# A change to a kernel

A Trainium2 kernel in Tile for eight cores. Each change is traced through the code before it is run; then its result is given, and at the end why.

## The inputs

From the reference program:

~~~python
D_MODEL = 1024
BATCH = 1
SEQ = 1024
DEPTH = 2
GRID_W = 64
CTX_LEN = 256
HEAD_DIM = 64
N_Q_HEADS = 16
N_KV_HEADS = 4
Q_PER_KV = N_Q_HEADS // N_KV_HEADS
D_ATTN = N_Q_HEADS * HEAD_DIM
D_KV = N_KV_HEADS * HEAD_DIM
D_LRU = D_MODEL
LRU_BLOCKS = 16
LRU_BLOCK = D_LRU // LRU_BLOCKS
CONV_W = 4
CONV_PAD_LEFT = 2
LRU_C = 8.0
ROPE_THETA = 10000.0
Q_BLOCK = 128
EPS = 1e-6
D_IN = 2 * D_ATTN + 2 * D_KV + 2 * D_LRU + 2 * D_MODEL
kernel_name = "hybrid_gqa_rglru_dit_trunk"
_drawn_inputs = setup_float32
def setup_float32(seed: int = 0) -> dict:
    key = jax.random.key(0)
    ks = jax.random.split(key, 20)
    def nrm(k, shape, s):
        return jax.random.normal(k, shape, jnp.float32) * s
    a0 = jax.random.uniform(ks[14], (DEPTH, 2, D_LRU), jnp.float32, minval=0.9, maxval=0.999)
    return {
        "x": nrm(ks[0], (BATCH, SEQ, D_MODEL), 1.0),
        "c": nrm(ks[1], (BATCH, D_MODEL), 1.0),
        "ctx": nrm(ks[2], (BATCH, CTX_LEN, D_MODEL), 1.0),
        "c_ctx": nrm(ks[3], (D_MODEL,), 1.0),
        "norm_g": 1.0 + nrm(ks[4], (DEPTH, D_MODEL), 0.05),
        "w_mod": nrm(ks[5], (DEPTH, D_MODEL, 3 * D_MODEL), 0.5 * D_MODEL ** -0.5),
        "b_mod": nrm(ks[6], (DEPTH, 3 * D_MODEL), 0.01),
        "w_in": nrm(ks[7], (DEPTH, D_MODEL, D_IN), D_MODEL ** -0.5),
        "q_norm_g": 1.0 + nrm(ks[8], (DEPTH, HEAD_DIM), 0.05),
        "k_norm_g": 1.0 + nrm(ks[9], (DEPTH, HEAD_DIM), 0.05),
        "conv_w": nrm(ks[10], (DEPTH, CONV_W, D_LRU), CONV_W ** -0.5),
        "conv_b": nrm(ks[11], (DEPTH, D_LRU), 0.01),
        "lru_gate_w": nrm(ks[12], (DEPTH, 2, 2, LRU_BLOCKS, LRU_BLOCK, LRU_BLOCK), LRU_BLOCK ** -0.5),
        "lru_gate_b": nrm(ks[13], (DEPTH, 2, 2, D_LRU), 0.01),
        "lru_lambda": jnp.log(a0) - jnp.log1p(-a0),
        "w_a_out": nrm(ks[15], (DEPTH, D_ATTN, D_MODEL), D_ATTN ** -0.5),
        "w_b_out": nrm(ks[16], (DEPTH, D_LRU, D_MODEL), D_LRU ** -0.5),
        "w_out": nrm(ks[17], (DEPTH, D_MODEL, D_MODEL), D_MODEL ** -0.5),
    }
def setup_float32(seed=0):
    import zlib
    import numpy as np
    out = dict(_drawn_inputs(seed))
    spreads = {}
    factors = {'ctx': 6.576,
     'c_ctx': 3.161,
     'norm_g': 3.872,
     'b_mod': 5.01,
     'q_norm_g': 8.0,
     'k_norm_g': 8.0,
     'conv_b': 8.0,
     'lru_gate_b': 8.0}
    for name, (base, spread) in spreads.items():
        noise = np.random.default_rng([zlib.crc32(name.encode()), seed]).standard_normal(out[name].shape)
        drawn = base * np.exp(spread * noise) if base else spread * noise
        out[name] = __import__('jax').numpy.asarray(drawn.astype(out[name].dtype))
    for name, factor in factors.items():
        out[name] = (out[name] * factor).astype(out[name].dtype)
    return out
def setup_inputs():
    return {k: jnp.asarray(v).astype(jnp.bfloat16) for k, v in setup_float32(0).items()}
~~~

## The kernel

This version passes the check below.

~~~python
import numpy as np
import concourse.bass as bass
from concourse import mybir
AF = mybir.ActivationFunctionType
OP = mybir.AluOpType
AX = mybir.AxisListType
F32 = mybir.dt.float32
F16 = mybir.dt.float16
BF = mybir.dt.bfloat16
I32 = mybir.dt.int32
G8 = [list(range(8))]
EPS = 1e-6
def input_shard_spec():
    ax = ("core_a", "core_b", "hbm")
    return {"x": (None, ax, None), "ctx": (None, ax, None)}
def _rope_tables():
    freqs = 10000.0 ** (-np.arange(16, dtype=np.float64) / 16)
    p = np.arange(128)
    tab = np.zeros((128, 8, 2, 32), np.float32)
    for t in range(8):
        rows = 2 * (2 * (t % 4) + p // 64) + t // 4
        cols = p % 64
        ang = np.concatenate([rows[:, None] * freqs, cols[:, None] * freqs], 1)
        tab[:, t, 0] = np.cos(ang)
        tab[:, t, 1] = np.sin(ang)
    return tab.reshape(128, 512)
def kernel(tc, ins, outs):
    nc = tc.nc
    pid = nc.sync.partition_id()
    kvh = pid // 2
    V, S, P, T = nc.vector, nc.scalar, nc.gpsimd, nc.tensor
    def after(inst, dep):
        tc.add_manual_dep(
            inst.ins, dep.ins.name,
            mybir.DependencyInfo(mybir.DependencyClass.Sync, mybir.DependencyReason.DATA),
            reason="keep the exchange ahead of the bulk load",
        )
    id32_d = nc.inline_tensor(np.eye(128, dtype=np.float32), name="id32c")
    rope_d = nc.inline_tensor(_rope_tables(), name="ropec")
    from contextlib import ExitStack
    from itertools import islice
    with ExitStack() as st:
        sb = st.enter_context(tc.sbuf_pool(name="sb", bufs=1))
        sb3 = st.enter_context(tc.sbuf_pool(name="sb3", bufs=3))
        sb2 = st.enter_context(tc.sbuf_pool(name="sb2", bufs=2))
        ps_1 = st.enter_context(tc.psum_pool(name="ps_1", bufs=3))
        ps_2 = st.enter_context(tc.psum_pool(name="ps_2", bufs=2))
        ps_p = st.enter_context(tc.psum_pool(name="ps_p", bufs=3))
        ps_t = ps_1
        sbp = st.enter_context(tc.sbuf_pool(name="sbp", bufs=6))
        def wv(*streams):
            live = [[g, n, 0] for g, n in streams]
            while live:
                x = min(live, key=lambda e: (e[2] + 0.5) / e[1])
                x[2] += 1
                if next(x[0], x) is x:
                    live.remove(x)
                else:
                    yield
        def weave(*streams):
            for _ in wv(*streams):
                pass
        def pj():
            return ps_p.tile([128, 512], F32, name="pj", tag="pj")
        def s1t():
            return ps_1.tile([128, 512], F32, name="s1", tag="s1")
        def s2t():
            return ps_2.tile([128, 2, 256], F32, name="s2", tag="s2")
        csl = bass.ds(pid * 128, 128)
        prc = sb.tile([16, 128], BF, name="prc")
        pra = sb.tile([22, 128], BF, name="pra")
        prb = sb.tile([22, 128], BF, name="prb")
        id32 = sb.tile([128, 128], F32, name="id32")
        id16 = sb.tile([128, 128], F16, name="id16")
        idb = sb.tile([128, 128], BF, name="idb")
        xin = sb.tile([128, 1024], BF, name="xin", tag="zsB")
        cin = sb.tile([32, 1024], BF, name="cin", tag="zaB")
        wmod = [sb.tile([128, 8, 3, 128], BF, name=f"wmod{l}", tag="tr" if l == 0 else "gmt") for l in range(2)]
        rope = sb.tile([128, 8, 2, 32], F32, name="rope")
        gqk = sb.tile([128, 2, 2, 64], F32, name="gqk")
        gqkb = sb.tile([128, 2, 2, 64], BF, name="gqkb")
        def load_wmod(l):
            wm = ins["w_mod"][l].rearrange("(k p) c -> p k c", p=128)
            return [nc.sync.dma_start(out=wmod[l][:, :, t, :], in_=wm[:, :, bass.ds(pid * 128 + t * 1024, 128)]) for t in range(3)]
        warm = sb.tile([128, 1], F32, name="warm")
        V.memset(warm[:], 0.0)
        S.activation(warm[:], warm[:], AF.Tanh)
        nc.scalar.dma_start(out=xin[:], in_=ins["x"][0])
        nc.scalar.dma_start(out=cin[:], in_=ins["ctx"][0])
        nc.scalar.dma_start(out=id32[:], in_=id32_d[:, :])
        load_wmod(0)
        nc.scalar.dma_start(out=prc[0:8, :], in_=ins["c"][0].rearrange("(k p) -> k p", p=128))
        nc.scalar.dma_start(out=prc[8:16, :], in_=ins["c_ctx"].rearrange("(k p) -> k p", p=128))
        nc.sync.dma_start(out=pra[16:22, :], in_=ins["b_mod"].rearrange("l (t c) -> (l t) c", t=3)[:, csl])
        nc.sync.dma_start(out=pra[0:16, :], in_=ins["norm_g"].rearrange("l (k p) -> (l k) p", p=128))
        def load_cols(l, dep1=None, dep2=None):
            wi = ins["w_in"][l].rearrange("(k p) c -> p k c", p=128)
            wt = sb.tile([128, 8, 384], BF, name="wt")
            wu = sb.tile([128, 8, 256], BF, name="wu")
            def ld(dst, src, dep=None):
                i = nc.sync.dma_start(out=dst, in_=src)
                if dep is not None:
                    after(i, dep)
            ld(wt[:, :, 64:128], wi[:, :, bass.ds(kvh * 64 + 1024, 64)], dep2)
            ld(wt[:, :, 0:64], wi[:, :, bass.ds(kvh * 64 + 1280, 64)], dep2)
            def rest():
                ld(wt[:, :, 128:256], wi[:, :, bass.ds(pid * 128, 128)], dep2)
                ld(wt[:, :, 256:384], wi[:, :, bass.ds(pid * 128 + 1536, 128)], dep2)
            def rest2(dep2):
                ld(wu[:, :, 0:128], wi[:, :, bass.ds(pid * 128 + 2560, 128)], dep2)
                ld(wu[:, :, 128:256], wi[:, :, bass.ds(pid * 128 + 3584, 128)], dep2)
            if dep1 is None:
                rest()
            if l:
                rest2(dep2)
            return wt, wu, rest2
        def load_big(l, deps, mid=None):
            wi = ins["w_in"][l].rearrange("(k p) c -> p k c", p=128)
            ws = []
            for src, dep in zip((wi[:, :, 4608:5632], wi[:, :, 5632:6656],
                        ins["w_b_out"][l].rearrange("(k p) c -> p k c", p=128),
                        ins["w_a_out"][l].rearrange("(k p) c -> p k c", p=128),
                        ins["w_out"][l].rearrange("(k p) c -> p k c", p=128)), deps):
                w = sb3.tile([128, 8, 1024], BF, name="big")
                after(nc.sync.dma_start(out=w[:], in_=src), dep)
                ws.append(w)
                if mid is not None and len(ws) == 3:
                    mid()
            return ws
        cols = load_cols(0, dep1=True, dep2=None)
        nc.sync.dma_start(out=prb[0:8, :], in_=ins["conv_w"].rearrange("l j c -> (l j) c")[:, csl])
        nc.sync.dma_start(out=prb[8:10, :], in_=ins["conv_b"][:, csl])
        nc.sync.dma_start(out=prb[10:18, :], in_=ins["lru_gate_b"].rearrange("l d g c -> (l d g) c")[:, csl])
        nc.sync.dma_start(out=prb[18:22, :], in_=ins["lru_lambda"].rearrange("l d c -> (l d) c")[:, csl])
        nc.sync.dma_start(out=rope[:], in_=rope_d[:, :].rearrange("p (t s f) -> p t s f", t=8, s=2))
        nc.sync.dma_start(out=gqkb[:, 0, :, :], in_=ins["k_norm_g"][:, :].partition_broadcast(128))
        nc.sync.dma_start(out=gqkb[:, 1, :, :], in_=ins["q_norm_g"][:, :].partition_broadcast(128))
        def newton(y, x, shape, tag):
            c = 0.703952253
            t = sb.tile(shape, F32, name=tag)
            V.tensor_scalar(out=t[:].bitcast(I32), in0=x.bitcast(I32), scalar1=1, scalar2=None, op0=OP.arith_shift_right)
            V.tensor_scalar(out=y.bitcast(I32), in0=t[:].bitcast(I32), scalar1=-1.0, scalar2=1595932665.0, op0=OP.mult, op1=OP.add)
            for m, a in ((-1.0, 2.38924456), (-0.5 * c * c * c, 1.5 * c)):
                V.tensor_tensor(out=t[:], in0=y, in1=y, op=OP.mult)
                V.scalar_tensor_tensor(out=t[:], in0=t[:], scalar=m, in1=x, op0=OP.mult, op1=OP.mult)
                V.scalar_tensor_tensor(out=y, in0=t[:], scalar=a, in1=y, op0=OP.add, op1=OP.mult)
        ones = sb.tile([128, 128], BF, name="ones")
        xT = sb.tile([128, 8, 160], F32, name="xT0")
        xsq = sb.tile([128, 8, 160], BF, name="xsq", tag="w")
        rb = sb.tile([128, 160], F32, name="rb", tag="sga")
        xv = sb.tile([128, 160], F32, name="xv", tag="kaT")
        pa = sb.tile([128, 38], F32, name="pa")
        modall = [sb.tile([128, 8, 3, 2], F32, name=f"modall{l}") for l in range(2)]
        s4 = sb.tile([128, 8, 2, 2], F16, name="s4")
        Gm, Sh, Gt = [], [], []
        def rsqrt_norm(xsq):
            p = s1t()
            for k in range(8):
                T.matmul(p[:, 0:160], lhsT=ones[:], rhs=xsq[:, k, :], start=k == 0, stop=k == 7)
            V.tensor_scalar(out=xv[:], in0=p[:, 0:160], scalar1=1.0 / 1024, scalar2=EPS, op0=OP.mult, op1=OP.add)
            newton(rb[:], xv[:], [128, 160], "kr")
        def times_rb(out, x):
            for eng, a, b in ((V, 0, 2), (P, 6, 8), (V, 2, 4), (V, 4, 6)):
                eng.tensor_tensor(out=out[:, a:b, :], in0=x[:, a:b, :], in1=rb[:].unsqueeze(1).to_broadcast([128, b - a, 160]), op=OP.mult)
        def mod_mm(l):
            mp = pj()
            for t in range(3):
                for k in range(8):
                    T.matmul(mp[:, t * 4:t * 4 + 4], lhsT=wmod[l][:, k, t, :], rhs=s4[:, k, :, :], start=k == 0, stop=k == 7)
            ms = sb.tile([128, 3, 2], F32, name=f"ms{l}")
            V.tensor_reduce(out=ms[:], in_=mp[:, 0:12].rearrange("p (t c h) -> p t c h", t=3, c=2), op=OP.add, axis=AX.X)
            V.tensor_tensor(out=ms[:], in0=ms[:], in1=pa[:, 32 + 3 * l:35 + 3 * l].unsqueeze(2).to_broadcast([128, 3, 2]), op=OP.add)
            return ms
        def mod_gather(l, ms):
            with tc.collective(replica_groups=G8, shared_outs=[modall[l][:]], sems=1) as cc:
                inc = cc.remote_dma_broadcast_einops(modall[l][:], ms[:], remote_sem=cc.sems[0], repeat="R p t c -> S p R t c")
                trig = cc.last_trigger
                cc.wait_inc(cc.sems[0], inc, acquire=[modall[l][:]])
            return trig
        def mod_use(l):
            g = sb.tile([128, 8, 2], F32, name=f"gm{l}")
            V.scalar_tensor_tensor(out=g[:], in0=modall[l][:, :, 1, :], scalar=1.0, in1=pa[:, 16 + 8 * l:24 + 8 * l].unsqueeze(2).to_broadcast([128, 8, 2]), op0=OP.add, op1=OP.mult)
            Gm.append(g)
            Sh.append(modall[l][:, :, 0, :])
        def mod_gate(l):
            gt = sb.tile([128, 8, 2], F32, name=f"gt{l}")
            V.tensor_scalar(out=gt[:], in0=modall[l][:, :, 2, :], scalar1=0.25, scalar2=None, op0=OP.mult)
            Gt.append(gt)
        def bc32(ap):
            return ap.unsqueeze(2).to_broadcast([128, 8, 32])
        def send_h(Hown, hf):
            w = Hown.shape[2]
            hall = sb.tile([128, 8, 8, w], F16, name=f"hall{hf}", tag=f"hall{hf}")
            with tc.collective(replica_groups=G8, shared_outs=[hall[:]], sems=1) as cc:
                inc = cc.remote_dma_broadcast_einops(hall[:], Hown[:], remote_sem=cc.sems[0], repeat="R p k f -> S p R k f")
                trig = cc.last_trigger
                cc.wait_inc(cc.sems[0], inc, acquire=[hall[:]])
            return hall, trig
        ET = mybir.EngineType
        order = {ET.PE, ET.DVE, ET.Activation}
        with tc.manual_schedule(engines=order):
            V.memset(ones[:], 1.0)
            V.tensor_copy(idb[:], id32[:])
            xq = [ps_1.tile([128, 1024], BF, name="xq", tag="s1") for _ in range(2)]
            for k in range(8):
                o = xq[k // 4][:, (k % 4) * 192:(k % 4 + 1) * 192]
                T.transpose(o.rearrange("p (h f) -> p h f", h=2)[:, :, 0:64], xin[:, k * 128:(k + 1) * 128], idb[:])
                T.transpose(o[:, 64:96], cin[:, k * 128:(k + 1) * 128], idb[0:32, 0:32])
            xqv = [x[:, 0:768].rearrange("p (k f) -> p k f", k=4)[:, :, 0:160] for x in xq]
            S.activation(xsq[:, 0:4, :], xqv[0], AF.Square)
            V.tensor_copy(xT[:, 4:8, :], xqv[1])
            S.activation(xsq[:, 4:8, :], xqv[1], AF.Square)
            V.tensor_copy(xT[:, 0:4, :], xqv[0])
            pa_ps = ps_t.tile([128, 1024], BF, name="tp", tag="s1")
            T.transpose(pa_ps[:, 0:16], prc[:, :], idb[0:16, 0:16])
            V.tensor_copy(pa[:, 0:16], pa_ps[:, 0:16])
            ct = sb.tile([128, 16], F32, name="ct")
            S.activation(ct[:], pa[:, 0:16], AF.Tanh, scale=0.5)
            cs = sb.tile([128, 16], F32, name="cs")
            V.scalar_tensor_tensor(out=cs[:], in0=ct[:], scalar=1.0, in1=pa[:, 0:16], op0=OP.add, op1=OP.mult)
            V.tensor_scalar(out=cs[:], in0=cs[:], scalar1=0.5, scalar2=None, op0=OP.mult)
            csv = cs[:].rearrange("p (c k) -> p k c", c=2)
            V.tensor_copy(s4[:, :, :, 0], csv)
            V.tensor_tensor(out=s4[:, :, :, 1], in0=csv, in1=s4[:, :, :, 0], op=OP.subtract)
            rsqrt_norm(xsq)
            pa_ps = ps_t.tile([128, 1024], BF, name="tp", tag="s1")
            T.transpose(pa_ps[:, 0:22], pra[:, :], idb[0:22, 0:22])
            V.tensor_copy(pa[:, 16:38], pa_ps[:, 0:22])
            ms0 = mod_mm(0)
            xn = sb.tile([128, 8, 160], F32, name="xn", tag="m1")
            times_rb(xn, xT)
        mtrig = mod_gather(0, ms0)
        with tc.manual_schedule(engines=order):
            mod_use(0)
            hA = sb.tile([128, 8, 96], F16, name="hA")
            hB = sb.tile([128, 8, 64], F16, name="hB")
            hc_t = sb.tile([128, 8, 32], F32, name="hc_t")
            P.tensor_tensor(out=hc_t[:], in0=xn[:, :, 64:96], in1=bc32(Gm[0][:, :, 1]), op=OP.mult)
            P.tensor_tensor(out=hA[:, :, 64:96], in0=hc_t[:], in1=bc32(Sh[0][:, :, 1]), op=OP.add)
            for h_, a in ((hA, 0), (hB, 96)):
                for k in range(8):
                    if k < 5:
                        h_last = V.tensor_scalar(out=h_[:, k, 0:64], in0=xn[:, k, a:a + 64], scalar1=Gm[0][:, k, 0:1], scalar2=Sh[0][:, k, 0:1], op0=OP.mult, op1=OP.add)
                    else:
                        S.activation(h_[:, k, 0:64], xn[:, k, a:a + 64], AF.Identity, scale=Gm[0][:, k, 0:1], bias=Sh[0][:, k, 0:1])
        hallA, trig = send_h(hA, 0)
        hallB, trig = send_h(hB, 1)
        V.tensor_copy(id16[:], id32[:])
        mod_gate(0)
        for dst, src in ((cols[0][:, :, 128:256], 0), (cols[0][:, :, 256:384], 1536)):
            after(nc.sync.dma_start(out=dst, in_=ins["w_in"][0].rearrange("(k p) c -> p k c", p=128)[:, :, bass.ds(pid * 128 + src, 128)]), trig)
        cols[2](trig)
        lg = sb.tile([128, 8, 128], BF, name="lg")
        V.memset(lg[:], 0.0)
        for b in range(2):
            after(nc.sync.dma_start(out=lg[b * 64:b * 64 + 64, :, b * 64:b * 64 + 64], in_=ins["lru_gate_w"].rearrange("l d g h i j -> h i (l d g) j")[bass.ds(pid * 2 + b, 1)][0]), trig)
        big = load_big(0, [trig] * 5, lambda: [after(i, trig) for i in load_wmod(1)])
        after(V.tensor_copy(gqk[:], gqkb[:]), h_last)
        V.tensor_scalar(out=gqk[:, 1, :, :], in0=gqk[:, 1, :, :], scalar1=0.125, scalar2=None, op0=OP.mult)
        def tables(l, eng, eng2, dep=None):
            def aft(i):
                if dep is not None:
                    after(i, dep)
            A = sb.tile([128, 9, 2, 64], F32, name="tabA")
            B = sb.tile([128, 8, 2, 64], F32, name="tabB")
            ng = sb.tile([128, 2, 64], F32, name="ng")
            aft(eng.tensor_scalar(out=ng[:], in0=gqk[:, :, l, :], scalar1=-1.0, scalar2=0.0, op0=OP.mult, op1=OP.add))
            aft(eng.tensor_copy(A[:, 8, :, :], gqk[:, :, l, :]))
            for w in range(2):
                g = gqk[:, w, l, :]
                for hf in range(2):
                    cc_ = rope[:, :, 0, hf * 16:hf * 16 + 16]
                    sn_ = rope[:, :, 1, hf * 16:hf * 16 + 16]
                    for s in range(2):
                        o = hf * 32 + s * 16
                        op_ = hf * 32 + (1 - s) * 16
                        gp = (ng[:, w, :] if s == 0 else g)[:, op_:op_ + 16]
                        aft(eng.tensor_tensor(out=A[:, 0:8, w, o:o + 16], in0=cc_, in1=g[:, o:o + 16].unsqueeze(1).to_broadcast([128, 8, 16]), op=OP.mult))
                        aft(eng2.tensor_tensor(out=B[:, :, w, o:o + 16], in0=sn_, in1=gp.unsqueeze(1).to_broadcast([128, 8, 16]), op=OP.mult))
            return A, B
        tab = tables(0, V, P)
        upad = sb.tile([128, 1286], F16, name="upad")
        for a, b in ((0, 2), (258, 261), (1285, 1286)):
            V.memset(upad[:, a:b], 0.0)
        V.memset(upad[:, 772:773], 0.0)
        vaug = sb.tile([128, 10, 65], F16, name="vaug")
        V.memset(vaug[:, :, 64:65], 1.0)
        kat = sb.tile([128, 10, 128], F16, name="kat")
        V.memset(kat[:, :, 127:128], 1.0)
        pb_ps = ps_t.tile([128, 1024], BF, name="tp", tag="s1")
        T.transpose(pb_ps[:, 0:22], prb[:, :], idb[0:22, 0:22])
        pb = sb.tile([128, 22], F32, name="pb")
        after(V.tensor_copy(pb[:], pb_ps[:, 0:22]), h_last)
        dconv = sb.tile([128, 8, 128], F16, name="dconv")
        for q in range(8):
            P.tensor_scalar(out=dconv[:, q, :], in0=id16[:], scalar1=pb[:, q:q + 1], scalar2=0.0, op0=OP.mult, op1=OP.add)
        lam = pb[:, 18:22]
        spa = sb.tile([128, 4], F32, name="spa")
        spb = sb.tile([128, 4], F32, name="spb")
        spc = sb.tile([128, 3, 4], F32, name="spc")
        S.activation(spa[:], lam, AF.Abs)
        S.activation(spa[:], spa[:], AF.Exp, scale=-1.0)
        S.activation(spa[:], spa[:], AF.Ln, bias=1.0)
        S.activation(warm[:], spa[:, 0:1], AF.Tanh)
        V.tensor_scalar(out=spb[:], in0=lam, scalar1=-1.0, scalar2=0.0, op0=OP.mult, op1=OP.max)
        V.tensor_tensor(out=spa[:], in0=spa[:], in1=spb[:], op=OP.add)
        V.tensor_scalar(out=spc[:, 0, :], in0=spa[:], scalar1=-4.0, scalar2=None, op0=OP.mult)
        V.tensor_scalar(out=spc[:, 1, :], in0=spa[:], scalar1=2.0, scalar2=None, op0=OP.mult)
        hgb = sb.tile([128, 8], F32, name="hgb")
        V.tensor_scalar(out=hgb[:], in0=pb[:, 10:18], scalar1=0.5, scalar2=None, op0=OP.mult)
        for l in range(2):
            last = l == 1
            tabA, tabB = tab
            wt, wu = cols[0], cols[1]
            nA = 64 if last else 96
            n = nA + 64
            i0 = 2 if last else 0
            hcx = sb.tile([128, 8, 256], F16, name="hcx", tag="w")
            V.tensor_copy(hcx[:].rearrange("p k (r f) -> p k r f", r=8), hallA[:, :, :, 64:96].rearrange("p r k f -> p k r f"))
            def htile(i, k):
                if i < 2:
                    return hcx[:, k, i * 128:(i + 1) * 128]
                return hk[(i - 2) // 4][:, k, (i - 2) % 4 * 128:(i - 2) % 4 * 128 + 128]
            hk = {}
            def relay(hf):
                hk[hf] = t = sb.tile([128, 8, 512], F16, name=f"hk{hf}", tag=("tr", "a")[hf])
                src = (hallA, hallB)[hf]
                for k in (0, 4):
                    V.tensor_copy(t[:, k:k + 4, :].rearrange("p k (r f) -> p k r f", r=8), src[:, :, k:k + 4, 0:64].rearrange("p r k f -> p k r f"))
            def hchunk(cn, k):
                return hcx[:, k, :] if cn == 0 else (hallA, hallB)[cn - 1][:, :, k, 0:64]
            def halfview(ap, cn):
                return ap.rearrange("p (r h f) -> p r h f", r=8, h=2)[:, :, cn - 1, :]
            ssk = sb.tile([128, 10], F32, name="ssk")
            kr = sb.tile([128, 10, 64], F32, name="kr")
            rvk = sb.tile([128, 10], F32, name="rvk")
            rk = sb.tile([128, 10], F32, name="rk")
            kaT = sb.tile([128, 1280], F16, name="kaT")
            def tpt(pool=ps_1, tag="s1"):
                return pool.tile([128, 1024], F16, name="tp", tag=tag)
            def kvproj(tl):
                nt, i = len(tl), tl[0]
                p = s1t()
                pv = p[:].rearrange("p (t c) -> p t c", c=128)
                for t, ii in enumerate(tl):
                    for k in range(8):
                        T.matmul(pv[:, t, :], lhsT=htile(ii, k), rhs=wt[:, k, 0:128], start=k == 0, stop=k == 7)
                ks = pv[:, 0:nt, 64:128]
                sq = sb2.tile([128, 4, 64], F32, name="sqk")
                S.activation(sq[:, 0:nt, :], ks, AF.Square)
                V.tensor_reduce(out=ssk[:, i:i + nt], in_=sq[:, 0:nt, :], op=OP.add, axis=AX.X)
                V.tensor_scalar(out=rvk[:, i:i + nt], in0=ssk[:, i:i + nt], scalar1=1.0 / 64, scalar2=EPS, op0=OP.mult, op1=OP.add)
                newton(rk[:, i:i + nt], rvk[:, i:i + nt], [128, nt], f"rkt{i}")
                S.copy(vaug[:, i:i + nt, 0:64], pv[:, 0:nt, 0:64])
                if i < 2:
                    V.tensor_tensor(out=kr[:, 0:2, :], in0=ks, in1=tabA[:, 8, 0, :].unsqueeze(1).to_broadcast([128, 2, 64]), op=OP.mult)
                else:
                    t2 = sb2.tile([128, 4, 64], F32, name="t2")
                    V.tensor_tensor(out=kr[:, i:i + 4, :], in0=ks, in1=tabA[:, i - 2:i + 2, 0, :], op=OP.mult)
                    kv5 = ks.rearrange("p t (x s f) -> p t x s f", x=2, s=2)
                    tb5 = tabB[:, i - 2:i + 2, 0, :].rearrange("p t (x s f) -> p t x s f", x=2, s=2)
                    t5 = t2[:].rearrange("p t (x s f) -> p t x s f", x=2, s=2)
                    for s in range(2):
                        V.tensor_tensor(out=t5[:, :, :, s, :], in0=kv5[:, :, :, 1 - s, :], in1=tb5[:, :, :, s, :], op=OP.mult)
                    P.tensor_tensor(out=kr[:, i:i + 4, :], in0=kr[:, i:i + 4, :], in1=t2[:], op=OP.add)
                V.tensor_tensor(out=kr[:, i:i + nt, :], in0=kr[:, i:i + nt, :], in1=rk[:, i:i + nt].unsqueeze(2).to_broadcast([128, nt, 64]), op=OP.mult)
                P.tensor_copy(kat[:, i:i + nt, 0:64], kr[:, i:i + nt, :])
                V.tensor_tensor(out=kat[:, i:i + nt, 64:127], in0=kr[:, i:i + nt, 0:63], in1=kat[:, i:i + nt, 0:63], op=OP.subtract)
            def ktrans(tl):
                nt, i = len(tl), tl[0]
                tp = tpt()
                for t in range(nt):
                    T.transpose(tp[:, t * 128:(t + 1) * 128], kat[:, i + t, :], id16[:])
                S.copy(kaT[:, i * 128:(i + nt) * 128], tp[:, 0:nt * 128])
            ssq = sb.tile([128, 10, 2], F32, name="ssq")
            qr = sb.tile([128, 10, 2, 64], F32, name="qr", tag="m1")
            qat = sb.tile([128, 10, 2, 128], F16, name="qat")
            P.memset(qat[:, :, :, 127], 0.0)
            QF = {}
            sga = sb.tile([128, 10, 128], F16, name="sga")
            def s2f():
                return s2t()[:].rearrange("p a f -> p (a f)")
            def qproj(i, pool=pj):
                p = pool()
                pv = (p if pool is s2f else p[:]).rearrange("p (t c) -> p t c", c=256)
                for t in range(2):
                    for k in range(8):
                        T.matmul(pv[:, t, :], lhsT=htile(i + t, k), rhs=wt[:, k, 128:384], start=k == 0, stop=k == 7)
                    yield
                qs = pv[:, :, 0:128]
                sq = sb2.tile([128, 4, 64], F32, name="sqk")
                S.activation(sq[:].rearrange("p (t h) d -> p t (h d)", t=2), qs, AF.Square)
                V.tensor_reduce(out=ssq[:, i:i + 2, :], in_=sq[:].rearrange("p (t h) d -> p t h d", t=2), op=OP.add, axis=AX.X)
                q4 = qs.rearrange("p t (h d) -> p t h d", h=2)
                if i < 2:
                    for t in range(2):
                        V.tensor_tensor(out=qr[:, t, :, :], in0=q4[:, t, :, :], in1=tabA[:, 8, 1, :].unsqueeze(1).to_broadcast([128, 2, 64]), op=OP.mult)
                else:
                    t2 = sb2.tile([128, 4, 64], F32, name="t2")
                    for t in range(2):
                        ti = i - 2 + t
                        V.tensor_tensor(out=qr[:, i + t, :, :], in0=q4[:, t, :, :], in1=tabA[:, ti, 1, :].unsqueeze(1).to_broadcast([128, 2, 64]), op=OP.mult)
                        s6 = q4[:, t, :, :].rearrange("p h (x s f) -> p h x s f", x=2, s=2)
                        t6 = t2[:, 2 * t:2 * t + 2, :].rearrange("p h (x s f) -> p h x s f", x=2, s=2)
                        b6 = tabB[:, ti, 1, :].rearrange("p (x s f) -> p x s f", x=2, s=2)
                        for s in range(2):
                            V.tensor_tensor(out=t6[:, :, :, s, :], in0=s6[:, :, :, 1 - s, :], in1=b6[:, :, s, :].unsqueeze(1).to_broadcast([128, 2, 2, 16]), op=OP.mult)
                    P.tensor_tensor(out=qr[:, i:i + 2, :, :].rearrange("p t h d -> p (t h) d"), in0=qr[:, i:i + 2, :, :].rearrange("p t h d -> p (t h) d"), in1=t2[:], op=OP.add)
                S.activation(sga[:, i:i + 2, :], pv[:, :, 128:256], AF.Tanh, scale=0.5)
                V.scalar_tensor_tensor(out=sga[:, i:i + 2, :], in0=sga[:, i:i + 2, :], scalar=1.0, in1=pv[:, :, 128:256], op0=OP.add, op1=OP.mult)
                yield
            def qfinish(tl):
                a, b = tl[0], tl[-1] + 1
                m = b - a
                rv = sb.tile([128, 4, 2], F32, name="rvq")
                V.tensor_scalar(out=rv[:, 0:m, :], in0=ssq[:, a:b, :], scalar1=1.0 / 64, scalar2=EPS, op0=OP.mult, op1=OP.add)
                rq = sb.tile([128, 4, 2], F32, name="rq")
                newton(rq[:, 0:m, :], rv[:, 0:m, :], [128, m, 2], f"rqt{m}")
                V.tensor_tensor(out=qat[:, a:b, :, 0:64], in0=qr[:, a:b, :, :], in1=rq[:, 0:m, :].unsqueeze(3).to_broadcast([128, m, 2, 64]), op=OP.mult)
                P.tensor_copy(qat[:, a:b, :, 64:127], qat[:, a:b, :, 0:63])
                yield
                prep2(tl, S.copy)
                yield
            ztok = sb.tile([128, 10, 128], F16, name="ztok")
            nm = sb.tile([128, 10, 3, 2], F32, name="nm")
            def pass1(tiles, keych):
                nt = len(tiles)
                for t, i in enumerate(tiles):
                    for cn, (k0, kn) in enumerate(keych):
                        for hd in range(2):
                            pr = s1t()
                            c = (hd * nt + t) * 128
                            T.matmul(pr[:, 0:kn], lhsT=QF[tiles[0]][:, c:c + 128], rhs=kaT[:, k0:k0 + kn], start=True, stop=True)
                            V.tensor_reduce(out=nm[:, i, cn, hd:hd + 1], in_=pr[:, 0:kn], op=OP.max, axis=AX.X, negate=True)
                        yield
                a, b = tiles[0], tiles[-1] + 1
                V.tensor_reduce(out=qat[:, a:b, :, 127], in_=nm[:, a:b, 0:len(keych), :].rearrange("p i c h -> p i h c"), op=OP.min, axis=AX.X)
            def prep2(tiles, copy=V.tensor_copy):
                nt = len(tiles)
                W = nt * 128
                if nt == 2:
                    qaT = sb.tile([128, 512], F16, name="qaTc", tag="hc_t")
                    qf = qaT[:]
                elif tiles[0] == 2:
                    qaT = sb.tile([128, 1024], F16, name="qaT")
                    qf = qaT[:]
                else:
                    qaT = sb.tile([128, 1024], F16, name="qaT1")
                    qf = qaT[:]
                tp = tpt()
                for hd in range(2):
                    for t, i in enumerate(tiles):
                        T.transpose(tp[:, (hd * nt + t) * 128:(hd * nt + t + 1) * 128], qat[:, i, hd, :], id16[:])
                copy(qf[:, 0:2 * W], tp[:, 0:2 * W])
                QF[tiles[0]] = qf
                return qf
            def fin2(tiles):
                nt = len(tiles)
                W = nt * 128
                tp = tpt(ps_2, "s2")
                for t, i in enumerate(tiles):
                    T.transpose(tp[:, t * 128:(t + 1) * 128], ztok[:, i, :], id16[:])
                if tiles[0] >= 2:
                    V.tensor_copy(zsA[tiles[0] // 6][:, :, 0:64], tp[:, 0:W].rearrange("p (r f) -> p r f", f=64))
                else:
                    V.tensor_copy(zsA[0][:, :, 64:96], tp[:, 0:256].rearrange("p (r f) -> p r f", f=32))
            def pass2(tiles, nk, qf, opool=pj):
                nt = len(tiles)
                W = nt * 128
                step = 512 // W
                for hd in range(2):
                    ov = None
                    pend = []
                    def pv_():
                        j, pt = pend.pop(0)
                        for e in range(step):
                            for t in range(nt):
                                T.matmul(ov[:, t, :], lhsT=pt[:, e * W + t * 128:e * W + (t + 1) * 128], rhs=vaug[:, j + e, :], start=j + e + t == 0, stop=j + e == nk - 1, skip_group_check=True)
                    for j in range(0, nk, step):
                        s_ = s2t()[:].rearrange("p a f -> p (a f)")
                        for e in range(step):
                            T.matmul(s_[:, e * W:(e + 1) * W], lhsT=kaT[:, (j + e) * 128:(j + e + 1) * 128], rhs=qf[:, hd * W:(hd + 1) * W], start=True, stop=True)
                        pt = sbp.tile([128, 512], F16, name="pt")
                        S.activation(pt[:], s_, AF.Exp)
                        pend.append((j, pt))
                        if len(pend) > 2:
                            if ov is None:
                                ov = opool()[:, 0:260].rearrange("p (t d) -> p t d", d=65)
                            pv_()
                        yield
                    if ov is None:
                        ov = opool()[:, 0:260].rearrange("p (t d) -> p t d", d=65)
                    while pend:
                        pv_()
                    rec = sb2.tile([128, 4], F32, name="rec")
                    V.reciprocal(rec[:, 0:nt], ov[:, 0:nt, 64])
                    for t, i in enumerate(tiles):
                        V.scalar_tensor_tensor(out=ztok[:, i, hd * 64:hd * 64 + 64], in0=ov[:, t, 0:64], scalar=rec[:, t:t + 1], in1=sga[:, i, hd * 64:hd * 64 + 64], op0=OP.mult, op1=OP.mult)
            kch = [(0, 512), (512, 512), (1024, 256)]
            g0, g1, g2 = [2, 3, 4, 5], [6, 7, 8, 9], [0, 1]
            CH = [(0, 256), (256, 512), (768, 512)]
            UOFF = [2, 261, 773]
            uc = sb.tile([128, 1280], F16, name="uc")
            sgb = sb.tile([128, 1280], F16, name="sgb")
            c0 = 256 if last else 0
            def uproj(cn):
                t0, N = CH[cn]
                p = s2f()
                for k in range(8):
                    T.matmul(p[:, 0:N], lhsT=wu[:, k, 0:128], rhs=hchunk(cn, k), start=k == 0, stop=k == 7)
                    if k == 3:
                        yield
                if cn == 0:
                    S.copy(upad[:, 2:258], p[:, 0:256])
                else:
                    S.copy(halfview(upad[:, 261:1285], cn), p.rearrange("p (r f) -> p r f", f=64))
                yield
            def gbproj(cn):
                t0, N = CH[cn]
                p = pj()
                for k in range(8):
                    T.matmul(p[:, 0:N], lhsT=wu[:, k, 128:256], rhs=hchunk(cn, k), start=k == 0, stop=k == 7)
                    if k == 3:
                        yield
                sg, pv = (sgb[:, 0:256], p[:, 0:256]) if cn == 0 else (halfview(sgb[:, 256:1280], cn), p[:].rearrange("p (r f) -> p r f", f=64))
                S.activation(sg, pv, AF.Tanh, scale=0.5)
                V.scalar_tensor_tensor(out=sg, in0=sg, scalar=1.0, in1=pv, op0=OP.add, op1=OP.mult)
                yield
            def conv():
                for cn, (t0, N) in enumerate(CH):
                    p = pj()
                    for j in range(4):
                        o_ = UOFF[cn] - 2 + j
                        T.matmul(p[:, 0:N], lhsT=dconv[:, l * 4 + j, :], rhs=upad[:, o_:o_ + N], start=j == 0, stop=j == 3)
                    S.activation(uc[:, t0:t0 + N], p[:, 0:N], AF.Identity, bias=pb[:, 8 + l:9 + l])
                    yield
            L = {}
            def gates(d):
                if d == 0:
                    L["tr"] = sb.tile([128, 2, 1280], F32, name="tr")
                    L["ti"] = sb.tile([128, 2, 1280], F16, name="ti", tag="ti")
                    L["a"] = sb.tile([128, 2, 1280], F32, name="a", tag="a")
                tr, ti_, a_ = L["tr"], L["ti"], L["a"]
                c_ = l * 2 + d
                for g in range(2):
                    q = l * 4 + d * 2 + g
                    for cn, (t0, N) in enumerate(CH):
                        p = pj()
                        T.matmul(p[:, 0:N], lhsT=lg[:, q, :], rhs=uc[:, t0:t0 + N], start=True, stop=True)
                        S.activation((tr if g == 0 else ti_)[:, d, t0:t0 + N], p[:, 0:N], AF.Tanh, scale=0.5, bias=hgb[:, q:q + 1])
                        yield
                S.activation(a_[:, d, :], tr[:, d, :], AF.Exp, scale=spc[:, 0, c_:c_ + 1], bias=spc[:, 0, c_:c_ + 1])
                S.activation(tr[:, d, :], tr[:, d, :], AF.Tanh, scale=spc[:, 1, c_:c_ + 1], bias=spc[:, 1, c_:c_ + 1])
                P.tensor_scalar(out=ti_[:, d, :], in0=ti_[:, d, :], scalar1=1.0, scalar2=1.0, op0=OP.mult, op1=OP.add)
                P.tensor_tensor(out=ti_[:, d, :], in0=ti_[:, d, :], in1=uc[:], op=OP.mult)
                yield
            def lru_tail():
                tr, ti_, a_ = L["tr"], L["ti"], L["a"]
                w_ = sb.tile([128, 2, 1280], F16, name="w", tag="w")
                for d in range(2):
                    V.scalar_tensor_tensor(out=w_[:, d, :], in0=a_[:, d, :], scalar=1.0, in1=tr[:, d, :], op0=OP.add, op1=OP.mult)
                    yield
                    V.tensor_tensor(out=w_[:, d, :], in0=w_[:, d, :], in1=ti_[:, d, :], op=OP.mult)
                    if d == 0:
                        V.tensor_tensor_scan(tr[:, 0, :], a_[:, 0, :], w_[:, 0, :], 0.0, op0=OP.mult, op1=OP.add)
                        yield
                V.tensor_tensor_scan(tr[:, 1, 0:256][:, ::-1], a_[:, 1, 0:256][:, ::-1], w_[:, 1, 0:256][:, ::-1], 0.0, op0=OP.mult, op1=OP.add)
                V.tensor_tensor_scan(tr[:, 1, 256:1280][:, ::-1], a_[:, 1, 256:1280][:, ::-1], w_[:, 1, 256:1280][:, ::-1], tr[:, 1, 0:1], op0=OP.mult, op1=OP.add)
                yield
                V.tensor_tensor(out=tr[:, 0, c0:], in0=tr[:, 0, c0:], in1=tr[:, 1, c0:], op=OP.add)
                if not last:
                    V.tensor_tensor(out=zsB[:, :, 64:96], in0=tr[:, 0, 0:256].rearrange("p (r f) -> p r f", r=8), in1=sgb[:, 0:256].rearrange("p (r f) -> p r f", r=8), op=OP.mult)
                for cn in (1, 2):
                    V.tensor_tensor(out=zsB[:, :, (0, nA)[cn - 1]:][:, :, 0:64], in0=halfview(tr[:, 0, 256:], cn), in1=halfview(sgb[:, 256:], cn), op=OP.mult)
                yield
            def a2a(dst, src):
                with tc.collective(replica_groups=G8, shared_outs=[dst[:]], sems=1) as cc:
                    inc = cc.remote_dma_broadcast_einops(dst[:], src[:], remote_sem=cc.sems[0], rearrange="R p S f -> S p R f")
                    trig = cc.last_trigger
                    cc.wait_inc(cc.sems[0], inc, acquire=[dst[:]])
                return trig
            def seq(*gens):
                for g in gens:
                    yield from g
            gmt = sb.tile([128, 16, 160], F16, name="gmt", tag="gmt")
            def gmerge():
                for c in range(0, 16, 2):
                    p = pj()
                    for e in range(2):
                        for o, w_, h_ in ((0, nA, hA), (nA, 64, hB)):
                            for k in range(8):
                                T.matmul(p[:, e * n + o:e * n + o + w_], lhsT=(wgA if c < 8 else wgB)[:, k, (c % 8 + e) * 128:(c % 8 + e + 1) * 128], rhs=h_[:, k, 0:w_], start=k == 0, stop=k == 7)
                    S.activation(gmt[:, c:c + 2, 0:n], p[:, 0:2 * n].rearrange("p (e f) -> p e f", e=2), AF.Tanh, scale=0.5)
                    yield
            def run(*gens):
                for _ in seq(*gens):
                    pass
            zsA = [sb.tile([128, 8, w], F16, name=f"zsA{hf}", tag=f"zsA{hf}") for hf, w in ((0, nA), (1, 64))]
            zaA = [sb.tile([128, 8, w], F16, name=f"zaA{hf}", tag=f"zaA{hf}") for hf, w in ((0, nA), (1, 64))]
            zsB = sb.tile([128, 8, n], F16, name="zsB", tag="zsB")
            zaB = sb.tile([128, 8, n], F16, name="zaB", tag="zaB")
            M = {}
            COL = ((0, nA), (nA, n))
            def yb(hf):
                if hf == 0:
                    M["m1"] = sb.tile([128, 8, 160], F16, name="m1h", tag="mT")
                    M["mT"] = sb.tile([128, 8, 160], F16, name="mT", tag="uc")
                m1 = M["m1"]
                a, b = COL[hf]
                for g in range(2):
                    p = pj()
                    pv = p[:, 0:4 * (b - a)].rearrange("p (c f) -> p c f", c=4)
                    for c in range(4):
                        for k in range(8):
                            T.matmul(pv[:, c, :], lhsT=wb[:, k, (4 * g + c) * 128:(4 * g + c + 1) * 128], rhs=zaB[:, k, a:b], start=k == 0, stop=k == 7)
                    c4 = slice(4 * g, 4 * g + 4)
                    V.scalar_tensor_tensor(out=m1[:, c4, a:b], in0=gmt[:, 8 + 4 * g:12 + 4 * g, a:b], scalar=1.0, in1=pv, op0=OP.add, op1=OP.mult)
                    yield
            def ya(hf):
                a, b = COL[hf]
                m1, mT = M["m1"], M["mT"]
                for g in range(2):
                    p = pj()
                    pv = p[:, 0:4 * (b - a)].rearrange("p (c f) -> p c f", c=4)
                    for c in range(4):
                        for k in range(8):
                            T.matmul(pv[:, c, :], lhsT=wa[:, k, (4 * g + c) * 128:(4 * g + c + 1) * 128], rhs=zaA[hf][:, k, :], start=k == 0, stop=k == 7)
                    c4 = slice(4 * g, 4 * g + 4)
                    m2 = sb2.tile([128, 4, 96], F16, name="m2")
                    V.scalar_tensor_tensor(out=m2[:, :, 0:b - a], in0=gmt[:, c4, a:b], scalar=1.0, in1=pv, op0=OP.add, op1=OP.mult)
                    V.tensor_tensor(out=mT[:, c4, a:b], in0=m1[:, c4, a:b], in1=m2[:, :, 0:b - a], op=OP.add)
                    yield
            def bcl(ap, w, m=4):
                return ap.unsqueeze(2).to_broadcast([128, m, w])
            def wo_h(hf, out):
                a, b = COL[hf]
                w = b - a
                x0 = 96 * hf
                mT = M["mT"]
                xsq = sb.tile([128, 8, w], BF, name=f"xsq{hf}", tag=f"zsA{hf}")
                xn = sb.tile([128, 8, w], F32, name=f"xn{hf}", tag=("qat", "qaT1")[hf])
                parts = [(0, 64, 0)] + ([(64, 96, 1)] if hf == 0 else [])
                for g in range(2):
                    p = pj()
                    pv = p[:, 0:4 * w].rearrange("p (c f) -> p c f", c=4)
                    c4 = slice(4 * g, 4 * g + 4)
                    for c in range(4):
                        for k in range(8):
                            T.matmul(pv[:, c, :], lhsT=wo[:, k, (4 * g + c) * 128:(4 * g + c + 1) * 128], rhs=mT[:, k, a:b], start=k == 0, stop=k == 7)
                    for c in range(4):
                        for u, v, q in parts:
                            xo = xT[:, 4 * g + c, x0 + u:x0 + v]
                            V.scalar_tensor_tensor(out=xo, in0=pv[:, c, u:v], scalar=Gt[0][:, 4 * g + c, q:q + 1], in1=xo, op0=OP.mult, op1=OP.add)
                    S.activation(xsq[:, c4, :], xT[:, c4, x0:x0 + w], AF.Square)
                    for u, v, q in parts:
                        P.tensor_tensor(out=xn[:, c4, u:v], in0=xT[:, c4, x0 + u:x0 + v], in1=bcl(Gm[1][:, c4, q], v - u), op=OP.mult)
                    yield
                p = pj()
                for k in range(8):
                    T.matmul(p[:, 0:w], lhsT=ones[:], rhs=xsq[:, k, :], start=k == 0, stop=k == 7)
                xv_ = sb.tile([128, w], F32, name=f"xv{hf}")
                rb_ = sb.tile([128, w], F32, name=f"rb{hf}")
                V.tensor_scalar(out=xv_[:], in0=p[:, 0:w], scalar1=1.0 / 1024, scalar2=EPS, op0=OP.mult, op1=OP.add)
                newton(rb_[:], xv_[:], [128, w], f"xnt{hf}")
                yield
                for eng, u, v in ((V, 0, 2), (P, 6, 8), (V, 2, 4), (V, 4, 6)):
                    eng.tensor_tensor(out=xn[:, u:v, :], in0=xn[:, u:v, :], in1=rb_[:].unsqueeze(1).to_broadcast([128, v - u, w]), op=OP.mult)
                h_ = sb.tile([128, 8, w], F16, name=("hA", "hB")[hf])
                if hf == 0:
                    P.tensor_tensor(out=h_[:, :, 64:96], in0=xn[:, :, 64:96], in1=bc32(Sh[1][:, :, 1]), op=OP.add)
                for k in range(8):
                    if k in (2, 4, 6, 7):
                        S.activation(h_[:, k, 0:64], xn[:, k, 0:64], AF.Identity, bias=Sh[1][:, k, 0:1])
                    else:
                        V.tensor_scalar(out=h_[:, k, 0:64], in0=xn[:, k, 0:64], scalar1=Sh[1][:, k, 0:1], scalar2=None, op0=OP.add)
                out.append((h_,) + send_h(h_, hf))
                yield
            def xgate():
                M["xg"] = xg = sb.tile([128, 3, 512], F32, name="xg", tag="a")
                for q in range(3):
                    p = pj()
                    for k in range(8):
                        o = p[(k // 4) * 64:(k // 4) * 64 + 64, (k % 4) * 128:(k % 4 + 1) * 128]
                        if q < 2:
                            T.transpose(o, xT[:, k, 96 * q:96 * q + 64], id32[:])
                        else:
                            T.matmul(o, lhsT=Gt[1][:, k, 0:1].to_broadcast([128, 64]), rhs=id32[:], start=True, stop=True)
                    S.copy(xg[:, q, :], p[:])
                    yield
            def wo_out(hf):
                a, b = COL[hf]
                mT, xg = M["mT"], M["xg"]
                p = pj()
                for k in range(8):
                    for e in range(2):
                        T.matmul(p[e * 64:e * 64 + 64, :], lhsT=mT[:, k, a:b], rhs=wo[:, k, e * 512:(e + 1) * 512], start=k == 0, stop=k == 7)
                tmp = sb.tile([128, 512], F32, name="otmp", tag="qat")
                V.tensor_tensor(out=tmp[:], in0=p[:], in1=xg[:, 2, :], op=OP.mult)
                oown = sb.tile([128, 512], BF, name=f"oown{hf}", tag=f"zsA{hf}")
                V.tensor_tensor(out=oown[:], in0=tmp[:], in1=xg[:, hf, :], op=OP.add)
                oall = sb.tile([128, 8, 512], BF, name=f"oall{hf}", tag=f"hall{hf}")
                with tc.collective(replica_groups=G8, shared_outs=[oall[:]], sems=1) as cc:
                    inc = cc.remote_dma_broadcast_einops(oall[:], oown[:], remote_sem=cc.sems[0], repeat="R p f -> S p R f")
                    cc.wait_inc(cc.sems[0], inc, acquire=[oall[:]])
                ov = outs[0][0].rearrange("(r h f) c -> h f r c", h=2, f=64)[hf]
                for e in range(2):
                    (nc.sync if e == 0 else nc.scalar).dma_start(out=ov[:, :, e * 512:(e + 1) * 512], in_=oall[e * 64:e * 64 + 64, :, :])
                yield
            relay(0)
            for tl in (g2, g0):
                kvproj(tl)
            run(qproj(2, s2f), qproj(4, s2f))
            relay(1)
            kvproj(g1)
            run(uproj(1), uproj(0), qfinish(g0))
            if not last:
                run(qproj(0), qfinish(g2))
            run(uproj(2))
            for tl in (g2, g0, g1):
                ktrans(tl)
            wgA, wgB, wb, wa, wo = big
            p1g0, p1g1 = pass1(g0, kch), pass1(g1, kch)
            qf_g1 = qfinish(g1)
            def ctx_attn():
                yield from pass1(g2, [(0, 256)])
                yield from pass2(g2, 2, prep2(g2))
            weave((p1g0, 12), (seq(conv(), qproj(6), qproj(8), gates(0), islice(qf_g1, 1), gates(1), *([] if last else [ctx_attn()])), 24 if last else 28))
            S.activation(L["tr"][:], L["tr"][:], AF.Sqrt, scale=0.25)
            qf0 = prep2(g0)
            run(qf_g1)
            run(gbproj(1), gbproj(2), *([] if last else [gbproj(0)]))
            if not last:
                mod_gather(1, mod_mm(1))
                mod_use(1)
                mod_gate(1)
            weave((pass2(g0, 10, qf0), 20), (lru_tail(), 6), (gmerge(), 8))
            if not last:
                fin2(g2)
            fin2(g0)
            a2a(zaB, zsB)
            ztrig = a2a(zaA[0], zsA[0])
            if not last:
                cols = load_cols(1, dep2=ztrig)
                tab = tables(1, P, P, ztrig)
                nxt = []
                run(yb(0), ya(0), wo_h(0, nxt))
            else:
                run(xgate(), yb(0), ya(0), wo_out(0))
            run(p1g1)
            qf1 = prep2(g1)
            weave((pass2(g1, 10, qf1, s1t), 20), (yb(1), 2))
            fin2(g1)
            a2a(zaA[1], zsA[1])
            if not last:
                run(ya(1), wo_h(1, nxt))
                (hA, hallA, _), (hB, hallB, trig) = nxt
                big = load_big(1, [trig] * 5)
            else:
                run(ya(1), wo_out(1))
~~~

## The check

Each version is built for the chip and then run in the instruction-level simulator with its race detector on. The run must end, and the outputs must be finite and agree with the reference within bounds. A version can fail by a data race, a semaphore race, a deadlock, NaN or inf, wrong values, a read of memory that it has not written, or a refusal by the build. The simulator fills memory that was never written with NaN and refuses most reads of bytes that still belong to an earlier tile. Tile gives a tile its slot at its first write; tiles of one tag take their slots in the order in which the code first writes them, while other ready work may be reordered; a deadlock over slots is found when the kernel is built.

## Change 1, to the kernel above

~~~diff
--- before.py
+++ after.py
@@ -114,7 +114,7 @@
             if l:
                 rest2(dep2)
             return wt, wu, rest2
-        def load_big(l, deps, mid=None):
+        def load_big(l, deps):
             wi = ins["w_in"][l].rearrange("(k p) c -> p k c", p=128)
             ws = []
             for src, dep in zip((wi[:, :, 4608:5632], wi[:, :, 5632:6656],
@@ -124,8 +124,6 @@
                 w = sb3.tile([128, 8, 1024], BF, name="big")
                 after(nc.sync.dma_start(out=w[:], in_=src), dep)
                 ws.append(w)
-                if mid is not None and len(ws) == 3:
-                    mid()
             return ws
         cols = load_cols(0, dep1=True, dep2=None)
         nc.sync.dma_start(out=prb[0:8, :], in_=ins["conv_w"].rearrange("l j c -> (l j) c")[:, csl])
@@ -254,7 +252,9 @@
         V.memset(lg[:], 0.0)
         for b in range(2):
             after(nc.sync.dma_start(out=lg[b * 64:b * 64 + 64, :, b * 64:b * 64 + 64], in_=ins["lru_gate_w"].rearrange("l d g h i j -> h i (l d g) j")[bass.ds(pid * 2 + b, 1)][0]), trig)
-        big = load_big(0, [trig] * 5, lambda: [after(i, trig) for i in load_wmod(1)])
+        for i in load_wmod(1):
+            after(i, trig)
+        big = load_big(0, [trig] * 5)
         after(V.tensor_copy(gqk[:], gqkb[:]), h_last)
         V.tensor_scalar(out=gqk[:, 1, :, :], in0=gqk[:, 1, :, :], scalar1=0.125, scalar2=None, op0=OP.mult)
         def tables(l, eng, eng2, dep=None):
@@ -712,28 +712,29 @@
             run(qproj(2, s2f), qproj(4, s2f))
             relay(1)
             kvproj(g1)
-            run(uproj(1), uproj(0), qfinish(g0))
+            run(uproj(1), qproj(6), qproj(8), uproj(0), qfinish(g0))
             if not last:
                 run(qproj(0), qfinish(g2))
-            run(uproj(2))
+            run(uproj(2), qfinish(g1))
             for tl in (g2, g0, g1):
                 ktrans(tl)
+            if not last:
+                ms1 = mod_mm(1)
             wgA, wgB, wb, wa, wo = big
             p1g0, p1g1 = pass1(g0, kch), pass1(g1, kch)
-            qf_g1 = qfinish(g1)
             def ctx_attn():
                 yield from pass1(g2, [(0, 256)])
                 yield from pass2(g2, 2, prep2(g2))
-            weave((p1g0, 12), (seq(conv(), qproj(6), qproj(8), gates(0), islice(qf_g1, 1), gates(1), *([] if last else [ctx_attn()])), 24 if last else 28))
+            weave((p1g0, 12), (seq(conv(), gates(0), gates(1), *([] if last else [ctx_attn()])), 17 if last else 21), (gmerge(), 8))
             S.activation(L["tr"][:], L["tr"][:], AF.Sqrt, scale=0.25)
             qf0 = prep2(g0)
-            run(qf_g1)
-            run(gbproj(1), gbproj(2), *([] if last else [gbproj(0)]))
             if not last:
-                mod_gather(1, mod_mm(1))
+                mod_gather(1, ms1)
                 mod_use(1)
                 mod_gate(1)
-            weave((pass2(g0, 10, qf0), 20), (lru_tail(), 6), (gmerge(), 8))
+            side = [gbproj(1), gbproj(2), *([] if last else [gbproj(0)]), lru_tail()]
+            weave((pass2(g0, 10, qf0), 20), (seq(*side), 10 if last else 12), (p1g1, 12))
+            qf1 = prep2(g1)
             if not last:
                 fin2(g2)
             fin2(g0)
@@ -743,12 +744,10 @@
                 cols = load_cols(1, dep2=ztrig)
                 tab = tables(1, P, P, ztrig)
                 nxt = []
-                run(yb(0), ya(0), wo_h(0, nxt))
             else:
-                run(xgate(), yb(0), ya(0), wo_out(0))
-            run(p1g1)
-            qf1 = prep2(g1)
-            weave((pass2(g1, 10, qf1, s1t), 20), (yb(1), 2))
+                run(xgate())
+            tail = seq(yb(0), ya(0), wo_out(0) if last else wo_h(0, nxt), yb(1))
+            weave((pass2(g1, 10, qf1, s1t), 20), (tail, 9))
             fin2(g1)
             a2a(zaA[1], zsA[1])
             if not last:
~~~

### Trace

**Step 1. Hunks in order.**
- `load_big` loses `mid`. It touches only the issue order of DMAs on `nc.sync`.
- `load_wmod(1)` now runs ahead of `load_big(0, ...)`. It touches `wmod[1]`, tag "gmt", `bufs=1`.
- `qproj(6)`, `qproj(8)` and the whole of `qfinish(g1)` move ahead of `ktrans`. They touch hk1 (tag "a"), `qat`, `ssq`, `sga`, qaT1, and tags "pj" and "s1".
- `mod_mm(1)` moves ahead of the first weave ("pj", `ms1`), with `mod_gather(1, ms1)` after it.
- `gmerge` moves into the first weave ("pj", `gmt`, two "big" tiles).
- `gbproj` and `p1g1` join the second weave with `pass2(g0)` and `lru_tail`. `qf1 = prep2(g1)` follows.
- `yb(0), ya(0), wo_h/wo_out(0), yb(1)` become one stream beside `pass2(g1)`. `xgate` runs alone before it.

**Step 2. Tag "gmt".** `wmod[1]` and `gmt` share one slot. Could `gmt` be written while `wmod[1]` still awaits its reader? Its only reader is `mod_mm(1)`. `ms1 = mod_mm(1)` stands before the weave holding `gmerge()`, so the 24 matmul groups come first and `S.activation(gmt[:, c:c + 2, 0:n]...)` second. Had `mod_mm(1)` stayed after the weave, `gmt` would have waited on a reader behind it; the move of `ms1` removes that. First writes run wmod1, gmt of layer 0, gmt of layer 1, and the layer 0 readers `yb` and `ya` end before layer 1's `gmerge`. `s4` and `pa` are written in the first manual block, before `mod_mm(1)`.

**Step 3. The "big" ring and the sync queue.** Three slots serve five tiles. Layer 0 places wgA, wgB and wb; wa waits for wgA's release and wo for wgB's. Both releases come from `gmerge`, now earlier. Does anything `gmerge` needs sit behind the wa load on `nc.sync`? wgA and wgB precede it, hA and hB are computed on chip, and the wmod1 loads, which `mod_mm(1)` needs, are now ahead of all five. wb must live until `yb(1)`, now after `wo_h(0)`: live then are wb, wa and wo, exactly three. In layer 1, wgA, wgB and wb take slots released by `yb(1)`, `ya(1)` and `wo_h(1)` of layer 0; layer 1's wa and wo wait for layer 1's `gmerge`. No cycle.

**Step 4. Tag "a" and tag "tr".** hk1 holds tag "a" and is read by `kvproj(g1)`, `qproj(6)` and `qproj(8)`. `L["a"]` is first written in `gates(0)`, in the first weave. All three readers now run earlier, since `relay(1)` and `kvproj(g1)` precede `run(uproj(1), qproj(6), qproj(8), ...)`. hk0 under "tr" is last read by `qproj(4)`. `xg` takes "a" in layer 1 after `lru_tail` has read `a_` in the second weave.

**Step 5. `qfinish(g1)` early.** Are its inputs written? `ssq[:, 6:10]` and `qr[:, 6:10]` come from the two qproj calls just before. Column 127 of `qat` is zeroed by `P.memset(qat[:, :, :, 127], 0.0)`. Its `prep2` fills qaT1 and sets `QF[6]`, read lazily by `p1g1` in the second weave. `pass1` writes column 127 of tiles 6..9 at its end, and only then does `qf1 = prep2(g1)` write a second qaT1 tile; the first one's readers, the 24 matmuls of `p1g1`, are done in code order. The small tiles rvq, rq and rqt4 (rqt2 for g2) are consumed within each `qfinish`, in the sequence g0, g2, g1.

**Step 6. PSUM slots.** "pj" has three banks. In the first weave, conv, gates and gmerge each write and read their bank between yields, and `ctx_attn` allocates each head's `ov` only after that head's one yield in `pass2` (nk=2, step=2). In the second weave `ov` of `pass2(g0)` is held from iteration 3 to 10, and one `gbproj` tile is held over its `k == 3` yield. The gbproj calls are sequential, so at most two banks are held. `p1g1` uses "s1" and the scores use "s2". In the tail weave `ov` sits in one "s1" bank because `opool` is `s1t`; yb, ya and wo use "pj", none across a yield. No slot waits on a later writer. Each `gmerge` bank runs its four start/stop groups one after another on disjoint columns, so an earlier group is finished before the next `start` clears bits.

**Step 7. `gbproj` beside `lru_tail`.** `sgb` must be complete before the product into `zsB`, and `hcx` (tag "w") must be free before `w_`. `side` chains gbproj(1), gbproj(2), gbproj(0), then `lru_tail` through `seq`, so `w_` is first written after the last reader of `hcx`. In layer 1 `gbproj(0)` is absent; there `c0` is 256 and the `sgb[:, 0:256]` product is under `if not last`. `tr` has had its Sqrt before this weave.

**Step 8. `wo_h(0)` beside `pass2(g1)`.** Its `xn0` takes tag "qat". Is `qat` still needed by `pass2(g1)`? That reads `qf1`, in qaT1; the last reader of `qat` is `prep2(g1)`, placed before. The old order met the same need only because `p1g1` came later with a fresh wait; here the new position of `qf1` closes it. `otmp` in `wo_out(0)` uses "qat" likewise. `xn1` takes "qaT1", but `wo_h(1)` stays after the weave. `xsq0` and `oown0` take zsA0, whose send `a2a(zaA[0], zsA[0])` is earlier. `mT` takes "uc", last read in `gates(1)`.

**Step 9. Collectives.** `send_h(h_, 0)` writes hall0, whose layer 0 readers are relay, uproj and gbproj, all before; the new hA tile follows `gmerge`'s reads. The order mod1, zaB, zaA0, hall0, zaA1, hall1 is unchanged and equal on all cores. `Gm[1]`, `Sh[1]` and `Gt[1]` are appended before the second weave. In layer 1 the output DMA on `nc.scalar` waits for oall0 amid exps; each core's `oown0` depends only on earlier work, so no core waits on a later one.

**Step 10. Names and generators.** `nxt` is set before `tail` is built; `M` is filled when `yb(0)` starts, before `ya` reads it; `M["xg"]` comes from `run(xgate())`. `ms1` exists only where `last` is false and is used only there. The wrong counts 9 and 12 only change the mix, as `wv` drains every stream. No new tag or larger tile appears, so space does not grow.

**Step 11. Weighing.** No fault was found. The riskiest new access is `xn0` over the "qat" slot while `pass2(g1)` still runs; `qf1 = prep2(g1)` before the tail weave closes it. Next comes `gmt` over `wmod[1]`, closed by `ms1 = mod_mm(1)`. The forecast is a pass, the remainder being slot behaviour in the scheduler that the printed lines do not show.

Verdict before the run: it passes the check (chance of passing: 88 in 100).

### Result

The version passed the check.

## Why change 1 passed

A near version deadlocked:

~~~text
concourse.bass_interp.DeadlockException: Deadlock detected!
Tile gmt_394 (needed by I-779, InstActivation from kernel.py::593) is waiting for a slot of tag 'gmt' (without tag= or offset=, a tile's tag is its name) of pool 'sb' (bufs=1); all of that tag's slots are held by wmod1_126.
Tile big_316 (needed by I-317, InstDMACopy from kernel.py::125) is waiting for a slot of tag 'big' (without tag= or offset=, a tile's tag is its name) of pool 'sb3' (bufs=3); all of that tag's slots are held by big_307, big_309, big_311.
[cut]
~~~

From that version to this one (the hunks that bear on the fault; 4 others are left out):

~~~diff
--- before.py
+++ after.py
@@ -713,26 +713,27 @@
             relay(1)
             kvproj(g1)
-            run(uproj(1), uproj(0), qfinish(g0))
+            run(uproj(1), qproj(6), qproj(8), uproj(0), qfinish(g0))
             if not last:
                 run(qproj(0), qfinish(g2))
-            run(uproj(2))
+            run(uproj(2), qfinish(g1))
             for tl in (g2, g0, g1):
                 ktrans(tl)
+            if not last:
+                ms1 = mod_mm(1)
             wgA, wgB, wb, wa, wo = big
             p1g0, p1g1 = pass1(g0, kch), pass1(g1, kch)
-            qf_g1 = qfinish(g1)
             def ctx_attn():
                 yield from pass1(g2, [(0, 256)])
                 yield from pass2(g2, 2, prep2(g2))
-            weave((p1g0, 12), (seq(conv(), qproj(6), qproj(8), gates(0), islice(qf_g1, 1), gates(1), *([] if last else [ctx_attn()])), 24 if last else 28), (gmerge(), 8))
+            weave((p1g0, 12), (seq(conv(), gates(0), gates(1), *([] if last else [ctx_attn()])), 17 if last else 21), (gmerge(), 8))
             S.activation(L["tr"][:], L["tr"][:], AF.Sqrt, scale=0.25)
             qf0 = prep2(g0)
-            run(qf_g1)
-            run(gbproj(1), gbproj(2), *([] if last else [gbproj(0)]))
             if not last:
-                mod_gather(1, mod_mm(1))
+                mod_gather(1, ms1)
                 mod_use(1)
                 mod_gate(1)
-            weave((pass2(g0, 10, qf0), 20), (lru_tail(), 6))
+            side = [gbproj(1), gbproj(2), *([] if last else [gbproj(0)]), lru_tail()]
+            weave((pass2(g0, 10, qf0), 20), (seq(*side), 10 if last else 12), (p1g1, 12))
+            qf1 = prep2(g1)
             if not last:
                 fin2(g2)
~~~

The easiest place to break is the slot of tag "gmt". `wmod[1]` and `gmt` share it (`bufs=1`), and `gmerge` now runs in the first weave. The line that keeps it right is `ms1 = mod_mm(1)`, placed before that weave: the last readers of `wmod[1]` come first, and `S.activation(gmt[:, c:c + 2, 0:n]...)` afterwards finds the slot free.

The near version's run shows what this prevents. It had `gmerge()` in the same weave but left `mod_gather(1, mod_mm(1))` after it. The message says `gmt_394`, needed by I-779, waits while the slot is held by `wmod1_126`; `big_316` waits on `big_307`, `big_309`, `big_311`, which are likely wgA, wgB and wb, since only `gmerge` releases the first two. Likely `mod_mm(1)` could not run ahead: `gmerge`'s "pj" tiles (three banks) stay unread while their activation waits, and `mod_mm` needs a later "pj" tile. The cut message does not show that link.

The rule comes from the message and the stated slot order: a tile waits until its slot's previous tile has had its last access, here its last read. In the kernel before the change, `gmerge` stood in the second weave, after `mod_mm(1)`. A deadlock found in the build gives no program.

On a chip. No chip run of this version is shown, and a pass in the simulator leaves that open.

The trace in hindsight. The forecast was right. Step 2 decided it and names the near version's fault exactly.
Step 2, "the 24 matmul groups": `mod_mm` issues 24 matmuls in 3 start/stop groups.
Step 8, "came later with a fresh wait": no wait line stands there; in the old code `p1g1` and `prep2(g1)` used `qat` after `wo_h(0)`, so `xn0` depended on work coded later.
Step 9, "readers are relay, uproj and gbproj": the `hcx` copy reads `hallA` too.
Step 10, "The wrong counts 9 and 12": the 12 of `p1g1` is its exact number of yields, so the step holds only for the 12 of `side`, which is one above its 11 yields in layer 0 (it equals its `next` calls), and for the 9, against 10 yields in layer 0 and 7 in layer 1.
The pass settles step 11's doubt about slots for this build.

To carry over. When a producer is moved earlier onto a one-slot tag, check that the last reader of the tag's previous tile is coded before the producer's first write or, if it is coded later, that it does not depend on that write or on work waiting behind it. Check also that this reader needs no PSUM slot that the waiting producer holds.
